# A change to a kernel

A Trainium2 kernel in Tile. Each change is traced through the code before it is run; then its result is given, and at the end why.

## The inputs

From the reference program:

~~~python
D_MODEL = 1024
BATCH = 1
SEQ = 512
DEPTH = 1
N_META = 16
NORM_EPS = 1e-6
ATT_HEADS = 8
ATT_QK_DIM = 64
ATT_V_DIM = 2 * ATT_QK_DIM
ATT_QK_WIDTH = ATT_HEADS * 2 * ATT_QK_DIM
ATT_WIDTH = ATT_HEADS * ATT_V_DIM
Q_BLOCK = 128
DN_HEADS = 8
DN_K_DIM = 128
DN_V_DIM = 128
DN_KEY_WIDTH = DN_HEADS * DN_K_DIM
DN_WIDTH = DN_HEADS * DN_V_DIM
DN_CONV = 4
DN_CONV_CH = 2 * DN_KEY_WIDTH + DN_WIDTH
DN_CHUNK = 64
IN_SIZES = (ATT_QK_WIDTH, ATT_QK_WIDTH, ATT_WIDTH, ATT_WIDTH,
            DN_KEY_WIDTH, DN_KEY_WIDTH, DN_WIDTH, DN_WIDTH, DN_HEADS, DN_HEADS,
            D_MODEL, D_MODEL)
IN_DIM = sum(IN_SIZES)
kernel_name = 'hybrid_diffattn_gdn_block'
_drawn_inputs = setup_inputs
def setup_inputs(seed: int = 0) -> dict:
    key = jax.random.key(seed)
    ks = jax.random.split(key, 20)
    nrm = jax.random.normal
    dt = jnp.exp(jax.random.uniform(ks[8], (DEPTH, DN_HEADS)) * (math.log(0.1) - math.log(0.001))
                 + math.log(0.001))
    return {
        'x': nrm(ks[0], (BATCH, SEQ, D_MODEL), jnp.float32),
        'meta_tokens': nrm(ks[1], (N_META, D_MODEL), jnp.float32),
        'norm_w': 1.0 + 0.02 * nrm(ks[2], (DEPTH, D_MODEL), jnp.float32),
        'w_in': nrm(ks[3], (DEPTH, D_MODEL, IN_DIM), jnp.float32) * D_MODEL ** -0.5,
        'lambda_q1': 0.1 * nrm(ks[4], (DEPTH, ATT_QK_DIM), jnp.float32),
        'lambda_k1': 0.1 * nrm(ks[5], (DEPTH, ATT_QK_DIM), jnp.float32),
        'lambda_q2': 0.1 * nrm(ks[6], (DEPTH, ATT_QK_DIM), jnp.float32),
        'lambda_k2': 0.1 * nrm(ks[7], (DEPTH, ATT_QK_DIM), jnp.float32),
        'attn_norm_w': 1.0 + 0.02 * nrm(ks[9], (DEPTH, ATT_V_DIM), jnp.float32),
        'conv_w': nrm(ks[10], (DEPTH, DN_CONV, DN_CONV_CH), jnp.float32) * DN_CONV ** -0.5,
        'a_log': jnp.log(jax.random.uniform(ks[11], (DEPTH, DN_HEADS), jnp.float32, 1.0, 16.0)),
        'dt_bias': dt + jnp.log(-jnp.expm1(-dt)),
        'dn_norm_w': 1.0 + 0.02 * nrm(ks[12], (DEPTH, DN_V_DIM), jnp.float32),
        'w_branch_attn': nrm(ks[13], (DEPTH, ATT_WIDTH, D_MODEL), jnp.float32) * ATT_WIDTH ** -0.5,
        'w_branch_delta': nrm(ks[14], (DEPTH, DN_WIDTH, D_MODEL), jnp.float32) * DN_WIDTH ** -0.5,
        'w_out': nrm(ks[15], (DEPTH, D_MODEL, D_MODEL), jnp.float32) * D_MODEL ** -0.5,
        'final_norm_w': 1.0 + 0.02 * nrm(ks[16], (D_MODEL,), jnp.float32),
    }
def setup_inputs(seed=0):
    import zlib
    import numpy as np
    out = dict(_drawn_inputs(seed))
    spreads = {}
    factors = {'norm_w': 3.842,
     'lambda_k1': 7.321,
     'lambda_q2': 7.785,
     'lambda_k2': 2.936,
     'attn_norm_w': 8.0,
     'dn_norm_w': 8.0,
     'final_norm_w': 2.856}
    for name, (base, spread) in spreads.items():
        noise = np.random.default_rng([zlib.crc32(name.encode()), seed]).standard_normal(out[name].shape)
        drawn = base * np.exp(spread * noise) if base else spread * noise
        out[name] = __import__('jax').numpy.asarray(drawn.astype(out[name].dtype))
    for name, factor in factors.items():
        out[name] = (out[name] * factor).astype(out[name].dtype)
    return out
~~~

## The kernel

This version passes the check below. Parts that the changes do not touch are left out, as marked.

~~~python
from contextlib import ExitStack
import numpy as np
import concourse.bass as bass
import concourse.tile as tile
from concourse import mybir
from concourse.masks import make_identity
from concourse._compat import with_exitstack
F32 = mybir.dt.float32
F32R = mybir.dt.float32r
BF16 = mybir.dt.bfloat16
AF = mybir.ActivationFunctionType
ALU = mybir.AluOpType
AX = mybir.AxisListType
PSUM = bass.MemoryType.PSUM
P = 128
D = 1024
KB = D // P
NM = 16
SEQ = 512
L = NM + SEQ
H = 8
NC = SEQ // P
# ... lines 23 to 26 left out
def dense_order():
# ... lines 28 to 36 left out
    for c in range(KB):
        order += [("ga", c), ("ya", c)]
# ... lines 39 to 55 stand in the diff
    def here(self):
        if self.arrival:
            return self.arrival, SP
        return (self.end, self.engine) if self.engine else (self.task.time, self.task.src)
    def spawn(self, gen, rank=None):
        time, src = self.here() if self.task else (0.0, SP)
        self.tasks.append(Task(gen, self.task.rank if rank is None else rank, time, src))
# ... lines 63 to 68 stand in the diff
            self.free[engine] += ns
        else:
# ... lines 71 to 78 left out
        self.task, self.engine, self.end, self.arrival = task, engine, begin, 0.0
        task.want = next(task.gen, None)
        task.time, task.src = self.here()
# ... lines 82 to 85 left out
        self.task = self.engine = None
    def wait(self, task, since):
        task.time, task.src = max((task.time, task.src), since)
        self.resume(task, None, 0.0)
    def settle(self):
        moved = True
        while moved:
            moved = False
# ... lines 94 to 101 stand in the diff
                elif task.want in self.events:
                    self.wait(task, self.events[task.want])
                else:
                    continue
# ... lines 106 to 125 left out
class Engine:
    def __init__(self, plan, name, real):
        self.plan, self.name, self.real = plan, name, real
# ... lines 129 to 137 left out
    def time(self, op, args, kw):
# ... lines 139 to 157 left out
        if self.name == ACT:
            return (51 if op == "copy" and psum else 94) + n / 1.2 + 50 * scalar + 93 * ("accum_out" in kw)
# ... lines 160 to 163 left out
            return 300 + 164 * n
        return 100 + n / 1.1
# ... lines 166 to 172 stand in the diff
    ET = mybir.EngineType
    ctx.enter_context(tc.manual_schedule(engines={ET.PE, ET.DVE, ET.Activation, ET.Pool, ET.SP}))
# ... lines 175 to 177 left out
    def mk(pl, shape, dt, tag, bufs=None):
        uid[0] += 1
        kw = {} if bufs is None else {"bufs": bufs}
        return pl.tile(shape, dt, tag=tag, name=f"{tag}_{uid[0]}", **kw)
    cst, hnp, wp = pool("cst"), pool("hnp"), pool("wp")
    ps = pool("ps", space=PSUM)
    sctx, dctx, actx = ExitStack(), ExitStack(), ExitStack()
    sp = sctx.enter_context(tc.tile_pool(name="sp", bufs=1, side="right"))
# ... lines 186 to 203 stand in the diff
        return cst.tile(shape, dt, tag=name, name=name)
    ticks = {}
    def tick(event, n):
        ticks[event] = ticks.get(event, 0) + 1
        if ticks[event] == n:
            done(event)
    nwb = mk(sp, [P, D], F32, "nwb")
    A.dma_start(out=nwb, in_=prow[:, 1296:2320].broadcast_to([P, D]))
    plan.events["nwb"] = plan.arrival, SP
    mt = mk(sp, [P, 2 * P], F32, "mt")
    A.dma_start(out=mt, in_=meta)
    plan.events["x0"] = plan.arrival, SP
    plan.free.update({ACT: 3800.0, DVE: 1000.0, POOL: 2100.0})
    ident = const([P, P], F32, "ident")
# ... lines 218 to 222 left out
    same = mk(sp, [P, NM], F32, "same")
# ... lines 224 to 233 left out
    wA, wD, nlam = (const([P, 1], F32, n) for n in ("wA", "wD", "nlam"))
    def constants():
        yield DVE
        V.tensor_reduce(out=same, in_=ident.rearrange("p (k t) -> p t k", t=NM), axis=AX.X, op=ALU.add)
        yield DVE
        V.tensor_copy(out=samb, in_=same.unsqueeze(1).broadcast_to([P, KB, NM]))
# ... lines 240 to 257 left out
        V.tensor_copy(out=identb, in_=ident)
        yield DVE
        V.tensor_scalar(out=amask, in0=lower, scalar1=-1.0, scalar2=-NEG, op0=ALU.add, op1=ALU.mult)
        yield DVE
        V.tensor_tensor(out=upm, in0=blk16, in1=upper[0:32, 0:32], op=ALU.mult)
# ... lines 263 to 266 left out
        V.tensor_copy(out=rep16[:, 0:16], in_=ident[0:16, 0:16])
        V.tensor_copy(out=rep16[:, 16:32], in_=ident[0:16, 0:16])
# ... lines 269 to 271 left out
        V.tensor_scalar_mul(out=wA, in0=pc[:, 104:105], scalar1=0.5 * (1.0 - LAM_INIT))
        V.tensor_scalar_mul(out=wD, in0=pc[:, 105:106], scalar1=0.5)
# ... lines 274 to 276 left out
        V.tensor_tensor(out=lt, in0=pl4[:, :, 0, :], in1=pl4[:, :, 1, :], op=ALU.mult)
        ls, le = mk(sp, [P, 2], F32, "ls"), mk(sp, [P, 2], F32, "le")
        yield DVE
        V.tensor_reduce(out=ls, in_=lt, axis=AX.X, op=ALU.add)
        yield ACT
        A.activation(out=le, in_=ls, func=AF.Exp)
        yield DVE
        V.tensor_tensor(out=nlam, in0=le[:, 1:2], in1=le[:, 0:1], op=ALU.subtract)
        yield DVE
        V.tensor_scalar_add(out=nlam, in0=nlam, scalar1=-LAM_INIT)
        done("const")
    weights = {}
    def split(n, raw):
        if n < len(ORDER):
            kind, pl = "w", wp
        else:
            kind, pl = "wo", None
# ... lines 294 to 298 left out
        A.copy(out=wh, in_=raw)
        yield DVE
        wl = mk(pl, [P, D], F32R, f"{kind}l", SLOTS[kind])
        V.tensor_tensor(out=wl, in0=raw, in1=wh.bitcast(F32), op=ALU.subtract)
# ... lines 303 to 305 left out
    def load_weights(n):
        yield ("raw",)
        yield SP
        raw = slot(wp, [P, D], F32, "raw")
# ... lines 310 to 332 left out
    def normalise(n):
        yield f"x{n}"
        w = P if n == 0 else D
        ss, rs, dg = (mk(sp, [P, k], F32, t, 3) for k, t in ((1, "ss"), (1, "rs"), (P, "dg")))
        yield ACT
        A.activation(out=mk(sp, [P, D], F32, "sq", 1)[:, :w], in_=xt[n], func=AF.Square, accum_out=ss)
# ... lines 339 to 344 left out
        src = ss
        if n == 0:
# ... lines 347 to 351 left out
            src = pt[:, 0:1]
        yield DVE
        V.tensor_scalar(out=ss, in0=src, scalar1=1.0 / D, scalar2=EPS, op0=ALU.mult, op1=ALU.add)
# ... lines 355 to 357 left out
        G.tensor_tensor(out=rs, in0=ss, in1=mhalf[:, 0:1], op=ALU.pow)
        yield DVE
        V.tensor_scalar_mul(out=dg, in0=ident, scalar1=rs)
        yield f"xw{n}"
        def part(pt, dst):
            yield ACT
# ... lines 364 to 370 stand in the diff
            yield PE
            pt = bank("pat")
            if n == 0:
                T.matmul(pt[:, 0:P], xt[0], dg, start=True, stop=True)
                pt = pt[:, 0:P].rearrange("p (k t) -> p k t", t=NM)
                dst = (slice(None), slice(0, KB), slice(0, NM))
            else:
# ... lines 378 to 380 left out
                dst = (slice(None), slice(4 * hf, 4 * hf + 4), slice(NM + P * (n - 1), NM + P * n))
# ... lines 382 to 387 left out
    gc, egc, negegc, egl, edl = (const([P, 4, 8], F32, n) for n in ("gc", "egc", "negegc", "egl", "edl"))
# ... lines 389 to 392 left out
    def gates():
# ... lines 394 to 396 left out
        A.copy(out=wbs[0], in_=wbr)
        yield DVE
        V.tensor_tensor(out=wbs[1], in0=wbr, in1=wbs[0].bitcast(F32), op=ALU.subtract)
        bdT = mk(sp, [16, L], F32, "bdT")
        for t0, nn in FULL:
            for e in ("hn0", "hn1", "hn2") if t0 == 0 else ("hn3", "hn4"):
                yield e
            yield ("pat",)
            pt = None
            for k in range(KB):
                yield PE
                pt = pt if k else bank("pat")
                for m, (i, j) in enumerate(PASSES):
                    T.matmul(pt[0:16, :nn], wbs[i][:, k, :], hn[j][:, k, t0:t0 + nn],
# ... lines 411 to 417 stand in the diff
        bd = mk(sp, [P, 5, 16], F32, "bd")
        for n in range(5):
            t0 = NM + P * n if n < 4 else 0
            T.transpose(pt[:, 16 * n:16 * n + 16], bdT[:, t0:t0 + P], ident[0:16, 0:16])
        yield DVE
        V.tensor_copy(out=bd, in_=pt[:, 0:80].rearrange("p (n c) -> p n c", c=16))
# ... lines 424 to 432 left out
        A.activation(out=ea, in_=pr[:, 256:264], func=AF.Exp)
# ... lines 434 to 452 left out
        V.tensor_tensor(out=z, in0=bd[:, :, 8:16], in1=pr[:, 264:272].unsqueeze(1).broadcast_to([P, 5, 8]), op=ALU.add)
        yield DVE
        V.scalar_tensor_tensor(out=ab, in0=z, scalar=-1.0, in1=z, op0=ALU.mult, op1=ALU.max)
        yield ACT
        A.activation(out=u1, in_=ab, func=AF.Exp, scale=-1.0)
        yield DVE
        V.tensor_scalar_add(out=s1, in0=u1, scalar1=2.0)
        yield DVE
        V.reciprocal(out=s1, in_=s1)
        yield DVE
        V.tensor_tensor(out=s1, in0=s1, in1=u1, op=ALU.mult)
        yield DVE
        V.tensor_tensor(out=s2, in0=s1, in1=s1, op=ALU.mult)
        yield DVE
        V.tensor_scalar_mul(out=pp, in0=s2, scalar1=1.0 / 17)
# ... lines 468 to 471 left out
        V.scalar_tensor_tensor(out=pp, in0=pp, scalar=1.0, in1=s1, op0=ALU.add, op1=ALU.mult)
        yield DVE
        V.tensor_scalar_max(out=z, in0=z, scalar1=0.0)
        yield DVE
        V.scalar_tensor_tensor(out=z, in0=pp, scalar=2.0, in1=z, op0=ALU.mult, op1=ALU.add)
        yield DVE
        V.scalar_tensor_tensor(out=g, in0=z, scalar=-1.0, in1=ea.unsqueeze(1).broadcast_to([P, 5, 8]), op0=ALU.mult,
                               op1=ALU.mult)
# ... lines 480 to 482 left out
        V.tensor_copy(out=mv[:, 0, :], in_=g[0:16, 4, :])
        V.tensor_copy(out=mv[:, 1, :], in_=beta[0:16, 4, :])
# ... lines 485 to 488 left out
        pt = bank("pdl")
# ... lines 490 to 493 left out
        V.tensor_copy(out=flat(gc), in_=pt[:, 0:32])
# ... lines 495 to 521 left out
        V.tensor_tensor(out=msel, in0=pt[0:32, 64:80].rearrange("p (x h) -> p x h", h=2),
                        in1=hsel.unsqueeze(1).broadcast_to([32, 8, 2]), op=ALU.mult)
        tick("pt", 2)
        yield DVE
        V.tensor_reduce(out=mgb, in_=msel, axis=AX.X, op=ALU.add)
# ... lines 527 to 529 left out
        V.tensor_tensor(out=mr, in0=upm.unsqueeze(1).broadcast_to([32, 4, 32]),
                        in1=mg.unsqueeze(2).broadcast_to([32, 4, 32]), op=ALU.mult)
# ... lines 532 to 537 left out
        V.tensor_copy(out=mgc, in_=p3[0:32, 0:4])
        yield DVE
        V.tensor_tensor(out=medl, in0=p3[0:32, 4:8], in1=mgc, op=ALU.subtract)
        give("pdl", p3)
        yield ACT
        A.activation(out=medl, in_=medl, func=AF.Exp)
# ... lines 544 to 549 left out
        V.tensor_tensor(out=Em, in0=p3[0:32, 0:128].rearrange("p (g i) -> p g i", i=32),
                        in1=mgc.unsqueeze(2).broadcast_to([32, 4, 32]), op=ALU.subtract)
        give("pdl", p3)
        yield ACT
        A.activation(out=Em, in_=Em, func=AF.Exp)
# ... lines 555 to 559 left out
        late["ap"] = actx.enter_context(tc.tile_pool(name="ap", bufs=1, side="right"))
        done("ap")
    od = [rp.tile([P, SEQ], F32, tag=f"od{h}", name=f"od{h}") for h in range(H)]
    oa = [rp.tile([P, SEQ], F32, tag=f"oa{h}", name=f"oa{h}") for h in range(H)]
    pair, att = {}, {}
    def chunk(c, o=NM):
        return slice(o + P * c, o + P * (c + 1))
    def conv_silu(banks, chan, t_lo, dst_tag, tags=("pd", "pd")):
        n = L - t_lo
        yield ("xp",)
        xp = slot(dp, [P, L + 3], F32, "xp")
        if t_lo == 0:
            yield POOL
            G.memset(xp[:, 0:3], 0.0)
        for (pd, t0, w), tag in zip(banks, tags):
# ... lines 575 to 581 stand in the diff
        yield ACT
        A.activation(out=y, in_=xp[:, 3 + t_lo:3 + L], func=AF.Copy, scale=convw[:, chan, 3:4])
        for j in (2, 1, 0):
            yield DVE
            V.scalar_tensor_tensor(out=y, in0=xp[:, j + t_lo:j + L], scalar=convw[:, chan, j:j + 1], in1=y,
                                   op0=ALU.mult, op1=ALU.add)
        th = xp[:, :n]
        yield ACT
        A.activation(out=th, in_=y, func=AF.Tanh, scale=0.5)
        dst = y
        if dst_tag:
            yield (dst_tag,)
            dst = slot(dp, [P, n], F32, dst_tag)
        yield DVE
        V.scalar_tensor_tensor(out=dst, in0=th, scalar=1.0, in1=y, op0=ALU.add, op1=ALU.mult)
        give("xp")
        return dst, y
    def after_dk(h, banks, tags=("pd", "pd")):
# ... lines 600 to 608 left out
        A.activation(out=sq, in_=q, func=AF.Square)
        pair["q", h] = q, sq
        done(f"dq{h}")
    def after_gate(h, banks, dst, event):
        pd = banks[0][0]
        yield ("gth",)
        yield ACT
        th = slot(late["ap"], [P, SEQ], F32, "gth")
# ... lines 617 to 623 stand in the diff
        pd = banks[0][0]
        yield ("aq",)
        q = slot(late["ap"], [P, 2, SEQ], F32R, "aq")
        for m, hi in enumerate((slice(0, 64), slice(64, 128))):
            lo = slice(64, 128) if m == 0 else slice(0, 64)
            yield ACT
# ... lines 630 to 636 stand in the diff
        yield ("ak",)
        k = slot(late["ap"], [P, 2, 2, L], F32R, "ak")
        for m, r in enumerate((slice(0, 64), slice(64, 128))):
            for pd, t0, w in banks:
                yield ACT
                A.copy(out=k[r, m, 0, t0:t0 + w], in_=pd[r])
                yield DVE
# ... lines 644 to 650 stand in the diff
                G.dma_start(out=k[o, m], in_=k[r, m])
                tick(f"ak{h}", 2)
            spawn(move())
        att["k", h] = k
    def after_av(h, banks):
        yield ("vT",)
        vT = slot(late["ap"], [P, L], F32, "vT")
# ... lines 658 to 664 stand in the diff
            yield ("pat",)
            yield PE
            pt = bank("pat").rearrange("p (n d) -> p n d", d=P)
            for n in range(nn):
# ... lines 669 to 675 stand in the diff
    kt_, s_, sd_, vs_, qe_ = 0, 1, 2, 3, 4
    def delta_pair(gi):
        hs = (2 * gi, 2 * gi + 1)
        E_, name = {}, lambda t: f"{t}/{gi}"
        kd, vr, at, mt = {}, {}, {}, {}
# ... lines 681 to 684 left out
        sc = slot(dp, [P, 2, 4, 8], F32, "sc")
        yield ("km",)
        km, vm = slot(dp, [P, 32], F32, "km"), mk(dp, [P, 32], F32, "vm", SLOTS["km"])
# ... lines 688 to 704 left out
        def keys(i):
# ... lines 706 to 708 left out
            def head():
                yield POOL
                G.tensor_copy(out=km[:, 16 * i:16 * i + 16], in_=k[:, 0:NM])
                tick(name("km"), 2)
            spawn(head())
# ... lines 714 to 736 stand in the diff
                yield DVE
                V.tensor_scalar_mul(out=t4[:, :, vs_], in0=t4[:, :, kt_], scalar1=0.25)
                yield POOL
                G.tensor_tensor(out=t4[:, :, vs_], in0=t4[:, :, vs_], in1=phalf[:, 0:4], op=ALU.pow)
# ... lines 741 to 750 left out
        def values(i):
# ... lines 752 to 756 left out
            tick(name("vm"), 2)
# ... lines 758 to 778 stand in the diff
            yield f"dk{h}"
            k = pair["k", h]
            q, sq = pair["q", h]
            def norms():
                yield ("pdl",)
                yield PE
                pt = bank("pdl")
# ... lines 786 to 788 left out
                V.tensor_scalar(out=sc[:, i, :, qe_], in0=pt[:, 0:4], scalar1=128 * EPS, scalar2=128 * EPS * 4e-6,
                                op0=ALU.mult, op1=ALU.add)
# ... lines 791 to 793 left out
            yield f"E{h}"
            yield f"s{h}"
            yield ("MT",)
# ... lines 797 to 817 stand in the diff
            for b in range(4):
                def put(b=b):
                    yield SP
                    S.dma_start(
                        out=scr[16 * i:16 * i + 16].rearrange("(c b) j i -> b j c i", b=4)[b],
                        in_=mt[i][32 * b:32 * b + 32, :, 32 * b:32 * b + 32])
# ... lines 824 to 923 left out
        TT = slot(dp, [P, 8, P], F32, "TT")
        t64 = mk(dp, [P, 8, 64], F32, "t64", 1)
        xs = mk(dp, [P, 8, 32], F32, "xs", 1)
# ... lines 927 to 965 left out
        V.transpose(out=tdt.rearrange("p x j -> p (x j)"), in_=td.rearrange("p x j -> p (x j)"))
        done(name("tdt"))
        sl = [slice(32 * b, 32 * b + 32) for b in range(4)]
        def diagonal():
            yield name("clear")
            yield name("tdt")
            for b in (1, 0, 3, 2):
                yield ACT
                A.copy(out=TT[sl[b], :, sl[b]], in_=tdt[sl[b]])
                done(name(f"diag{b}"))
            yield ACT
            A.copy(out=t64[0:32, :, 0:32], in_=td[0:32])
            yield ACT
            A.copy(out=t64[32:64, :, 32:64], in_=td[32:64])
# ... lines 980 to 1030 stand in the diff
            V.tensor_copy(out=t64[64:128, 4 * i:4 * i + 4], in_=px[64:128])
# ... lines 1032 to 1038 stand in the diff
            V.tensor_scalar_mul(out=TT[0:64, 4 * i:4 * i + 4, 64:128], in0=py[0:64], scalar1=-1.0)
            give("pdl", py)
            done(f"T{hs[i]}")
        def steps(i):
            h = hs[i]
            yield f"T{h}"
            yield name("state")
            yield f"v{h}"
            yield f"sd{h}"
# ... lines 1048 to 1127 stand in the diff
            yield f"qe{h}"
            sq, co = vr[i], mk(dp, [P, NC], F32, "co", 2)
            yield ACT
            A.activation(out=sq, in_=o, func=AF.Square)
            yield DVE
            V.tensor_reduce(out=co, in_=sq, axis=AX.X, op=ALU.add)
            give("vr")
            yield DVE
            V.scalar_tensor_tensor(out=co, in0=co, scalar=1.0 / P, in1=sc[:, i, :, qe_], op0=ALU.mult, op1=ALU.add)
            yield POOL
            G.tensor_tensor(out=co, in0=co, in1=mhalf[:, 0:4], op=ALU.pow)
# ... lines 1139 to 1159 stand in the diff
            spawn(steps(i))
        yield name("TT")
        give("TT")
        yield name("delta")
        give("sc")
        tick("delta", H // 2)
    def attention(h):
# ... lines 1167 to 1177 left out
        def combine(i, st, es):
# ... lines 1179 to 1196 left out
            dst = pT[:, 0:i + 1, :].rearrange("p n q -> p (n q)")
            if i % 2:
                yield ACT
                A.copy(out=dst, in_=pt[:, :w])
            else:
                yield DVE
                V.tensor_copy(out=dst, in_=pt[:, :w])
            if i < NC - 1:
# ... lines 1205 to 1211 stand in the diff
                yield PE
                T.transpose(po[0:16, P:2 * P], es[0][:, N - 16:N], ident)
                give("e")
                yield ACT
                A.copy(out=pT[0:16, 4, :], in_=po[0:16, P:2 * P])
            yield PE
            for n in range(i + 2):
                r = slice(0, P) if n <= i else slice(0, 16)
                T.matmul(po[:, 0:P], pT[r, n if n <= i else 4, :], vs[r, n, :], start=n == 0, stop=n == i + 1)
# ... lines 1221 to 1227 stand in the diff
            yield ("e",)
            yield ("e",)
            st = mk(ap, [P, 8], F32, "ast", 3)
            es = [mk(ap, [P, L], F32, "e", SLOTS["e"])[:, :N] for _ in range(2)]
            sums = (l0[:, i:i + 1], st[:, 4:5])
            if N <= 512:
                yield ("psc",)
                yield PE
                sc = bank("psc")
# ... lines 1237 to 1242 left out
                for m in range(2):
                    yield ACT
                    A.activation(out=es[m], in_=sc[:, m, :N], func=AF.Exp, bias=st[:, 2 + m:3 + m], scale=0.125,
                                 accum_out=sums[m])
                give("psc")
            else:
                w = N // 2
                for m in range(2):
                    yield ("psc",)
                    yield PE
                    sc = bank("psc")
# ... lines 1254 to 1270 left out
        ss = mk(ap, [P, NC], F32, "ass", 2)
        yield ACT
        A.activation(out=sq, in_=o, func=AF.Square)
        yield DVE
        V.tensor_reduce(out=ss, in_=sq, axis=AX.X, op=ALU.add)
        give("e")
        yield DVE
        V.tensor_tensor(out=l0, in0=l0, in1=l0, op=ALU.mult)
        yield DVE
        V.tensor_scalar_mul(out=l0, in0=l0, scalar1=EPS)
        yield DVE
        V.scalar_tensor_tensor(out=ss, in0=ss, scalar=1.0 / P, in1=l0, op0=ALU.mult, op1=ALU.add)
# ... lines 1283 to 1285 left out
        V.tensor_tensor(out=o, in0=o, in1=ss.unsqueeze(2).broadcast_to([P, NC, P]), op=ALU.mult)
        yield f"az{h}"
        yield ("pat",)
        yield PE
        pt = bank("pat")
        for c in range(NC):
# ... lines 1292 to 1298 stand in the diff
    def again(tag, dt=F32):
        uid[0] += 1
        return rp.tile([P, SEQ], dt, tag=tag, name=f"{tag}_{uid[0]}")
    AFTER = dict(dk=after_dk, dv=after_dv, dq=after_dq, aq=after_aq, ak=after_ak, av=after_av)
    parts, th_, m1, mg = {}, {}, {}, {}
    def branch(h, of, name):
# ... lines 1305 to 1307 left out
        hi, lo = (mk(late["fp"], [P, SEQ], F32R, t, SLOTS["br"]) for t in ("brH", "brL"))
        yield ACT
        A.copy(out=hi, in_=of[h])
        yield DVE
        V.tensor_tensor(out=lo, in0=of[h], in1=hi.bitcast(F32), op=ALU.subtract)
# ... lines 1313 to 1324 stand in the diff
        if name == "yd":
# ... lines 1326 to 1337 stand in the diff
        hi, lo = again(f"oa{c}", F32R), mk(late["fp"], [P, SEQ], F32R, "mgL", KB)
        yield ACT
        A.copy(out=hi, in_=m1[c])
        yield DVE
        V.tensor_tensor(out=lo, in0=m1[c], in1=hi.bitcast(F32), op=ALU.subtract)
        mg[c] = hi, lo
        done(f"mg{c}")
# ... lines 1345 to 1353 stand in the diff
            for n in range(2):
                yield f"w{n}"
                for m, (i, j) in enumerate(PASSES):
                    for k in range(KB):
                        yield PE
                        T.matmul(dst[n][hb][:, c0:c0 + nn], weights[n][i][:, k * P:(k + 1) * P], hn[j][:, k, t0:t0 + nn],
# ... lines 1360 to 1365 left out
    def dense():
        yield from first_products()
        for n, (name, i) in list(enumerate(ORDER))[2:]:
# ... lines 1369 to 1373 left out
            banks = []
# ... lines 1375 to 1402 left out
        for hf in range(2):
            for tb in range(NC):
# ... lines 1405 to 1407 left out
                for k in range(KB):
# ... lines 1409 to 1416 left out
                    if tb == NC - 1 and k % 2:
                        give("wo")
                spawn(finish(hf, tb, pd, tag, fin[tb], fnw, xr), 1)
    def finish(hf, tb, pd, tag, ssq, fnw, xr):
        gp = late["gp"]
        t = xr[hf, tb]
# ... lines 1423 to 1429 stand in the diff
        give("th")
# ... lines 1431 to 1434 left out
        V.tensor_tensor(out=s, in0=ssq[:, 0:1], in1=ssq[:, 1:2], op=ALU.add)
        yield DVE
        V.tensor_scalar(out=s, in0=s, scalar1=1.0 / D, scalar2=EPS, op0=ALU.mult, op1=ALU.add)
# ... lines 1438 to 1478 left out
    for task, rank in ((loads(), 0), (constants(), 5), (gates(), 0), (deltas(), 0), (branches(), 1), (pools(), 0), (dense(), 4)):
# ... lines 1480 to 1509 left out
def kernel(**inputs):
# ... lines 1511 to 1514 left out
    for name, a in layout(inputs).items():
        a = np.ascontiguousarray(a)
        arrays[f"in_{name}_dram"] = a
        args.append(nc.dram_tensor(f"in_{name}_dram", a.shape, mybir.dt.from_np(a.dtype), kind="ExternalInput").ap())
    args.append(nc.dram_tensor("out_0_dram", (SEQ, D), F32, kind="ExternalOutput").ap())
# ... lines 1520 to 1523 left out
~~~

## The check

Each version is built for the chip and then run in the instruction-level simulator with its race detector on. The run must end, and the outputs must be finite and agree with the reference within bounds. A version can fail by a data race, a semaphore race, a deadlock, NaN or inf, wrong values, a read of memory that it has not written, or a refusal by the build. The simulator fills memory that was never written with NaN and refuses most reads of bytes that still belong to an earlier tile. Tile gives a tile its slot at its first write; tiles of one tag take their slots in the order in which the code first writes them, while other ready work may be reordered; a deadlock over slots is found when the kernel is built.

## Change 1, to the kernel above

~~~diff
--- before.py
+++ after.py
@@ -39,17 +39,21 @@
     return order
 ORDER = dense_order()
 PASSES = ((0, 0), (0, 1), (1, 0))
+BANKS = dict(pd=2, pat=2, pdl=3)
+ALL_BANKS = 6
 PE, DVE, ACT, POOL, SP = "PE", "DVE", "ACT", "POOL", "SP"
-SLOTS = dict(raw=3, w=2, wo=4, pd=2, psc=1, pat=2, pdl=4, xp=2, y=2, kT=2, qT=2, ktd=2, vr=2, E=2, AT=2, MT=2, sc=2, km=1,
+SLOTS = dict(raw=3, w=2, wo=4, psc=1, xp=2, y=2, kT=2, qT=2, ktd=2, vr=2, E=2, AT=2, MT=2, sc=2, km=1,
              ts=1, msub=1, TT=1, gth=1, aq=2, ak=1, vT=1, vs=1, e=4, pT=2, ao=1, br=8, th=2)
 class Task:
     def __init__(self, gen, rank, time, src):
         self.gen, self.rank, self.time, self.src, self.want, self.slot = gen, rank, time, src, (), 0
 class Plan:
     HOP = {PE: 200, DVE: 130, ACT: 140, POOL: 90, SP: 0}
-    def __init__(self, slots):
+    def __init__(self, slots, kinds, banks):
         self.free = dict.fromkeys((PE, DVE, ACT, POOL, SP), 0.0)
         self.slots = {k: [(0.0, SP, i) for i in range(n)] for k, n in slots.items()}
+        self.slots["bank"] = [(0.0, SP, i) for i in range(banks)]
+        self.kinds = dict(kinds)
         self.events, self.tasks = {}, []
         self.task, self.engine, self.end, self.arrival = None, None, 0.0, 0.0
         self.dma = self.hwdge = 0.0
@@ -63,6 +67,9 @@
     def done(self, event):
         self.events[event] = self.here()
     def give(self, slots, which=0):
+        if slots in self.kinds:
+            self.kinds[slots] += 1
+            slots = "bank"
         self.slots[slots].append((*self.here(), which))
     def spend(self, engine, ns):
         if self.task is None:
@@ -94,8 +101,13 @@
             for task in sorted(self.tasks, key=lambda t: t.rank):
                 if task.want == ():
                     self.wait(task, (0.0, SP))
-                elif isinstance(task.want, tuple) and self.slots[task.want[0]]:
-                    free = self.slots[task.want[0]]
+                elif isinstance(task.want, tuple):
+                    kind = task.want[0]
+                    free = self.slots["bank" if kind in self.kinds else kind]
+                    if not free or self.kinds.get(kind) == 0:
+                        continue
+                    if kind in self.kinds:
+                        self.kinds[kind] -= 1
                     free.sort()
                     *since, task.slot = free.pop(0)
                     self.wait(task, tuple(since))
@@ -166,7 +178,7 @@
 @with_exitstack
 def hybrid_block(ctx: ExitStack, tc: tile.TileContext, x, meta, wblk, wbd, wout, pcol, prow, out):
     nc = tc.nc
-    plan = Plan(SLOTS)
+    plan = Plan(SLOTS, BANKS, ALL_BANKS)
     T, V, A, G, S = (Engine(plan, n, e) for n, e in
                      ((PE, nc.tensor), (DVE, nc.vector), (ACT, nc.scalar), (POOL, nc.gpsimd), (SP, nc.sync)))
     spawn, done = plan.spawn, plan.done
@@ -186,18 +198,12 @@
     rp = pool("rp")
     dp = dctx.enter_context(tc.tile_pool(name="dp", bufs=1))
     late = {}
-    halves = [mk(ps, [P, 512], F32, "pdl", 2) for _ in range(SLOTS["pdl"] // 2)]
-    def bank(tag):
-        if tag == "pdl":
-            n = plan.task.slot
-            return halves[n // 2][:, n % 2 * 256:n % 2 * 256 + 256]
-        return mk(ps, [P, 2, 512] if tag == "psc" else [P, 512], F32, tag, SLOTS[tag])
+    banks_ = [mk(ps, [P, 512], F32, f"bank{n}") for n in range(ALL_BANKS)]
+    names_ = [b.tensor.name for b in banks_]
+    def bank(kind):
+        return mk(ps, [P, 2, 512], F32, kind, SLOTS[kind]) if kind == "psc" else banks_[plan.task.slot]
     def give(kind, at=None):
-        if kind == "pdl":
-            n = [h.tensor.name if hasattr(h, "tensor") else h.name for h in halves].index(at.tensor.name)
-            plan.give(kind, 2 * n + (at.offset % 512 >= 256))
-        else:
-            plan.give(kind)
+        plan.give(kind, names_.index(at.tensor.name) if kind in BANKS else 0)
     def slot(pl, shape, dt, tag):
         return mk(pl, shape, dt, tag, SLOTS[tag])
     def const(shape, dt, name):
@@ -364,7 +370,7 @@
             A.copy(out=hn[0][dst], in_=pt)
             yield DVE
             V.tensor_tensor(out=hn[1][dst], in0=pt, in1=hn[0][dst].bitcast(F32), op=ALU.subtract)
-            give("pat")
+            give("pat", pt)
             tick(f"hn{n}", 1 if n == 0 else 2)
         for hf in range(1 if n == 0 else 2):
             yield ("pat",)
@@ -411,7 +417,7 @@
                              start=k == 0 and m == 0, stop=k == KB - 1 and m == 2)
             yield DVE
             V.tensor_copy(out=bdT[:, t0:t0 + nn], in_=pt[0:16, :nn])
-            give("pat")
+            give("pat", pt)
         yield ("pdl",)
         yield PE
         pt = bank("pdl")
@@ -575,7 +581,7 @@
             yield ACT
             A.copy(out=xp[:, 3 + t0:3 + t0 + w], in_=pd)
             if tag:
-                give(tag)
+                give(tag, pd)
         yield ("y",)
         yt = slot(dp, [P, L], F32, "y")
         y = yt[:, :n]
@@ -617,7 +623,7 @@
         A.activation(out=th, in_=pd, func=AF.Tanh, scale=0.5)
         yield DVE
         V.scalar_tensor_tensor(out=dst, in0=th, scalar=1.0, in1=pd, op0=ALU.add, op1=ALU.mult)
-        give("pd")
+        give("pd", pd)
         give("gth")
         done(event)
     def after_aq(h, banks):
@@ -630,7 +636,7 @@
             A.copy(out=q[hi, m, :], in_=pd[hi])
             yield DVE
             V.tensor_tensor(out=q[lo, m, :], in0=pd[hi], in1=q[hi, m, :].bitcast(F32), op=ALU.subtract)
-        give("pd")
+        give("pd", pd)
         att["q", h] = q
         done(f"aq{h}")
     def after_ak(h, banks):
@@ -644,7 +650,7 @@
                 V.tensor_tensor(out=k[r, m, 1, t0:t0 + w], in0=pd[r], in1=k[r, m, 0, t0:t0 + w].bitcast(F32),
                                 op=ALU.subtract)
                 if m == 1:
-                    give("pd")
+                    give("pd", pd)
             o = slice(64, 128) if m == 0 else slice(0, 64)
             def move(o=o, r=r, m=m):
                 yield POOL
@@ -658,7 +664,7 @@
         for pd, t0, w in banks:
             yield ACT
             A.copy(out=vT[:, t0:t0 + w], in_=pd)
-            give("pd")
+            give("pd", pd)
         yield ("vs",)
         vs = slot(late["ap"], [P, 5, P], F32, "vs")
         for n0, nn, w in ((0, 4, P), (4, 1, 16)):
@@ -669,7 +675,7 @@
                 T.transpose(pt[0:w, n, :], vT[:, (n0 + n) * P:(n0 + n) * P + w], ident)
             yield ACT
             A.copy(out=vs[0:w, n0:n0 + nn, :], in_=pt[0:w, 0:nn, :])
-            give("pat")
+            give("pat", pt)
         give("vT")
         att["v", h] = vs
         done(f"av{h}")
@@ -714,23 +720,19 @@
             yield ("ktd",)
             kd[i] = slot(dp, [P, NC, P], F32, "ktd")
             t4 = sc[:, i, :, :]
-            for c2 in (0, 2):
-                yield ("pdl",)
-                yield PE
-                pt = bank("pdl").rearrange("p (c d) -> p c d", d=P)
-                for c in range(2):
-                    T.transpose(pt[:, c, :], k[:, chunk(c2 + c)], ident)
-                def evac(c2=c2, pt=pt):
-                    yield ACT
-                    A.copy(out=kd[i][:, c2:c2 + 2, :], in_=pt)
-                    give("pdl", pt)
-                    for c in (c2, c2 + 1):
-                        yield ACT
-                        A.activation(out=mk(dp, [P, P], F32, "sqk", 1), in_=kd[i][:, c, :], func=AF.Square,
-                                     accum_out=t4[:, c, kt_:kt_ + 1])
-                    tick(f"ss{h}", 2)
-                spawn(evac())
-            yield f"ss{h}"
+            yield ("pdl",)
+            yield PE
+            pt = bank("pdl").rearrange("p (c d) -> p c d", d=P)
+            for c in range(NC):
+                T.transpose(pt[:, c, :], k[:, chunk(c)], ident)
+            yield ACT
+            A.copy(out=kd[i], in_=pt)
+            give("pdl", pt)
+            done(f"kd{h}")
+            for c in range(NC):
+                yield ACT
+                A.activation(out=mk(dp, [P, P], F32, "sqk", 1), in_=kd[i][:, c, :], func=AF.Square,
+                             accum_out=t4[:, c, kt_:kt_ + 1])
             yield DVE
             V.tensor_scalar_add(out=t4[:, :, kt_], in0=t4[:, :, kt_], scalar1=4e-6)
             def root():
@@ -758,21 +760,16 @@
             yield ("vr",)
             vr[i] = slot(dp, [P, NC, P], F32, "vr")
             yield f"vs{h}"
-            for c2 in (0, 2):
-                yield ("pdl",)
-                yield PE
-                pt = bank("pdl").rearrange("p (c d) -> p c d", d=P)
-                for c in range(2):
-                    T.transpose(pt[:, c, :], v[:, chunk(c2 + c)], ident)
-                def evac(c2=c2, pt=pt):
-                    yield DVE
-                    V.tensor_tensor(out=vr[i][:, c2:c2 + 2, :], in0=pt,
-                                    in1=sc[:, i, c2:c2 + 2, vs_].unsqueeze(2).broadcast_to([P, 2, P]), op=ALU.mult)
-                    give("pdl", pt)
-                    tick(f"v{h}", 2)
-                spawn(evac())
-            yield f"v{h}"
+            yield ("pdl",)
+            yield PE
+            pt = bank("pdl").rearrange("p (c d) -> p c d", d=P)
+            for c in range(NC):
+                T.transpose(pt[:, c, :], v[:, chunk(c)], ident)
             give("y")
+            yield DVE
+            V.tensor_tensor(out=vr[i], in0=pt, in1=sc[:, i, :, vs_].unsqueeze(2).broadcast_to([P, NC, P]), op=ALU.mult)
+            give("pdl", pt)
+            done(f"v{h}")
         def products(i):
             h = hs[i]
             yield f"dq{h}"
@@ -797,21 +794,23 @@
             mt[i] = slot(dp, [P, NC, P], F32, "MT")
             yield ("AT",)
             at[i] = slot(dp, [P, NC, P], F32, "AT")
-            for c in range(NC):
+            for c2 in range(0, NC, 2):
                 yield ("pdl",)
                 yield PE
-                pg = bank("pdl")
-                T.matmul(pg[:, 0:P], k[:, chunk(c)], k[:, chunk(c)], start=True, stop=True)
-                T.matmul(pg[:, P:2 * P], k[:, chunk(c)], q[:, chunk(c, 0)], start=True, stop=True)
-                def evac(c=c, pg=pg):
+                pg = bank("pdl").rearrange("p (c x) -> p c x", x=2 * P)
+                for c in (c2, c2 + 1):
+                    T.matmul(pg[:, c - c2, 0:P], k[:, chunk(c)], k[:, chunk(c)], start=True, stop=True)
+                    T.matmul(pg[:, c - c2, P:2 * P], k[:, chunk(c)], q[:, chunk(c, 0)], start=True, stop=True)
+                def evac(c2=c2, pg=pg):
+                    for c in (c2, c2 + 1):
+                        yield DVE
+                        V.scalar_tensor_tensor(out=mt[i][:, c, :], in0=pg[:, c - c2, 0:P], scalar=sc[:, i, c, s_:s_ + 1],
+                                               in1=E_[i][:, c, :], op0=ALU.mult, op1=ALU.mult)
+                    tick(f"m{h}", 2)
                     yield DVE
-                    V.scalar_tensor_tensor(out=mt[i][:, c, :], in0=pg[:, 0:P], scalar=sc[:, i, c, s_:s_ + 1],
-                                           in1=E_[i][:, c, :], op0=ALU.mult, op1=ALU.mult)
-                    tick(f"m{h}", NC)
-                    yield DVE
-                    V.tensor_tensor(out=at[i][:, c, :], in0=pg[:, P:2 * P], in1=E_[i][:, c, :], op=ALU.mult)
+                    V.tensor_tensor(out=at[i][:, c2:c2 + 2, :], in0=pg[:, :, P:2 * P], in1=E_[i][:, c2:c2 + 2, :], op=ALU.mult)
                     give("pdl", pg)
-                    tick(f"a{h}", NC)
+                    tick(f"a{h}", 2)
                 spawn(evac())
             spawn(norms())
             yield f"m{h}"
@@ -980,51 +979,50 @@
             done(name("t64"))
         spawn(diagonal())
         yield ("pdl",)
-        px = None
+        yield PE
+        px = bank("pdl")
         for b in (1, 3):
-            yield PE
-            px = px or bank("pdl")
             for x_ in range(8):
                 T.matmul(px[sl[b], 32 * x_:32 * x_ + 32], mt[x_ // 4][sl[b - 1], x_ % 4, sl[b]], td[sl[b - 1], x_, :],
                          start=True, stop=True)
-            def evac(b=b, px=px):
-                dst, src = xs[sl[b]], px[sl[b]].rearrange("p (x j) -> p x j", j=32)
+        for b in (1, 3):
+            def evac(b=b):
+                dst, src = xs[sl[b]], px[sl[b], 0:256].rearrange("p (x j) -> p x j", j=32)
                 if b == 1:
                     yield DVE
                     V.tensor_copy(out=dst, in_=src)
                 else:
                     yield ACT
                     A.copy(out=dst, in_=src)
-                done(name(f"xs{b}"))
                 tick(name("px"), 2)
             spawn(evac())
         yield name("px")
         give("pdl", px)
         yield name("t64")
+        yield ("pdl",)
+        yield PE
+        pb = bank("pdl")
+        py = pb.rearrange("p (s x j) -> p s x j", s=2, j=32)
         for b in (1, 3):
-            yield ("pdl",)
-            yield PE
-            py = bank("pdl").rearrange("p (x j) -> p x j", j=32)
             for x_ in range(8):
-                T.matmul(py[sl[b - 1], x_, :], xs[sl[b], x_, :], TT[sl[b], x_, sl[b]], start=True, stop=True)
+                T.matmul(py[sl[b - 1], 0, x_, :], xs[sl[b], x_, :], TT[sl[b], x_, sl[b]], start=True, stop=True)
                 if b == 1:
-                    T.matmul(py[sl[b], x_, :], TT[sl[b], x_, sl[b]], xs[sl[b], x_, :], start=True, stop=True)
-            def evac(b=b, py=py):
-                if b == 1:
-                    yield DVE
-                    V.tensor_scalar_mul(out=t64[32:64, :, 0:32], in0=py[32:64], scalar1=-1.0)
-                    done(name("low"))
-                yield ACT
-                A.mul(TT[sl[b - 1], :, sl[b]], py[sl[b - 1]], -1.0)
-                give("pdl", py)
-                tick(name("up"), 2)
-            spawn(evac())
-        yield name("low")
-        yield name("up")
+                    T.matmul(py[sl[b], 1, x_, :], TT[sl[b], x_, sl[b]], xs[sl[b], x_, :], start=True, stop=True)
+        def low():
+            yield DVE
+            V.tensor_scalar_mul(out=t64[32:64, :, 0:32], in0=py[32:64, 1], scalar1=-1.0)
+            tick(name("levels"), 2)
+        spawn(low())
+        for b in (1, 3):
+            yield ACT
+            A.mul(TT[sl[b - 1], :, sl[b]], py[sl[b - 1], 0], -1.0)
+        tick(name("levels"), 2)
+        yield name("levels")
+        give("pdl", pb)
         def square(i):
             yield ("pdl",)
             yield PE
-            px = bank("pdl").rearrange("p (x j) -> p x j", j=64)
+            px = bank("pdl")[:, 0:256].rearrange("p (x j) -> p x j", j=64)
             for c in range(NC):
                 T.matmul(px[64:128, c, :], mt[i][0:64, c, 64:128], t64[0:64, 4 * i + c, :], start=True, stop=True)
             yield DVE
@@ -1032,7 +1030,7 @@
             give("pdl", px)
             yield ("pdl",)
             yield PE
-            py = bank("pdl").rearrange("p (x j) -> p x j", j=64)
+            py = bank("pdl")[:, 0:256].rearrange("p (x j) -> p x j", j=64)
             for c in range(NC):
                 T.matmul(py[0:64, c, :], t64[64:128, 4 * i + c, :], TT[64:128, 4 * i + c, 64:128], start=True, stop=True)
             yield DVE
@@ -1048,80 +1046,58 @@
             k, (q, _), o = pair["k", h], pair["q", h], mt[i]
             state = S_[i]
             for c in range(NC):
+                ev = f"{h}/{c}"
                 yield ("pdl",)
                 yield PE
                 pk = bank("pdl")
                 T.matmul(pk[:, 0:P], k[:, chunk(c)], state, start=True, stop=True)
-                t = {}
-                def rhs(c=c, pk=pk, t=t):
-                    yield DVE
-                    t["v"] = mk(dp, [P, P], F32, "vin", 2)
-                    V.scalar_tensor_tensor(out=t["v"], in0=pk[:, 0:P], scalar=negegc[:, c, h:h + 1], in1=vr[i][:, c, :],
-                                           op0=ALU.mult, op1=ALU.add)
-                    done(f"vin{h}/{c}")
-                    tick(f"pk{h}/{c}", 2)
-                spawn(rhs())
-                yield PE
                 T.matmul(pk[:, P:2 * P], q[:, chunk(c, 0)], state, start=True, stop=True)
                 if c == NC - 1:
                     give("kT")
                     give("qT")
-                def carry(c=c, pk=pk, t=t):
+                t = {}
+                def carry(c=c, pk=pk, t=t, ev=ev):
                     yield ACT
-                    t["q"] = mk(dp, [P, P], F32, "qs", 2)
+                    t["q"] = mk(dp, [P, P], F32, "qs", 4)
                     A.activation(out=t["q"], in_=pk[:, P:2 * P], func=AF.Copy, scale=egc[:, c, h:h + 1])
-                    done(f"qs{h}/{c}")
-                    tick(f"pk{h}/{c}", 2)
-                    yield f"pk{h}/{c}"
-                    give("pdl", pk)
+                    done(f"qs{ev}")
                 spawn(carry())
-                yield f"vin{h}/{c}"
-                yield ("pdl",)
+                yield DVE
+                vin = mk(dp, [P, P], F32, "vin", 2)
+                V.scalar_tensor_tensor(out=vin, in0=pk[:, 0:P], scalar=negegc[:, c, h:h + 1], in1=vr[i][:, c, :],
+                                       op0=ALU.mult, op1=ALU.add)
+                yield f"qs{ev}"
                 yield PE
-                pw = bank("pdl")
-                T.matmul(pw[:, 0:P], TT[:, 4 * i + c, :], t["v"], start=True, stop=True)
+                T.matmul(pk[:, 0:P], TT[:, 4 * i + c, :], vin, start=True, stop=True)
                 if c == NC - 1:
                     tick(name("TT"), 2)
-                def scaled(c=c, pw=pw, t=t):
+                def scaled(c=c, pk=pk, t=t, ev=ev):
                     yield ACT
                     t["u"] = mk(dp, [P, P], F32, "u", 2)
-                    A.activation(out=t["u"], in_=pw[:, 0:P], func=AF.Copy, scale=sc[:, i, c, s_:s_ + 1])
-                    done(f"u{h}/{c}")
-                    tick(f"pw{h}/{c}", 2)
+                    A.activation(out=t["u"], in_=pk[:, 0:P], func=AF.Copy, scale=sc[:, i, c, s_:s_ + 1])
+                    done(f"u{ev}")
                 spawn(scaled())
                 if c < NC - 1:
                     yield DVE
                     ud = mk(dp, [P, P], F32, "ud", 2)
-                    V.tensor_scalar_mul(out=ud, in0=pw[:, 0:P], scalar1=sc[:, i, c, sd_:sd_ + 1])
-                tick(f"pw{h}/{c}", 2)
-                def free(c=c, pw=pw):
-                    yield f"pw{h}/{c}"
-                    give("pdl", pw)
-                spawn(free())
-                yield ("pdl",)
-                po = bank("pdl")
+                    V.tensor_scalar_mul(out=ud, in0=pk[:, 0:P], scalar1=sc[:, i, c, sd_:sd_ + 1])
+                yield f"u{ev}"
+                yield PE
                 if c < NC - 1:
-                    yield PE
-                    T.matmul(po[:, P:2 * P], kd[i][:, c, :], ud, start=True, stop=True)
-                def output(c=c, po=po, t=t):
-                    yield f"u{h}/{c}"
-                    yield PE
-                    T.matmul(po[:, 0:P], at[i][:, c, :], t["u"], start=True, stop=True)
-                    yield f"qs{h}/{c}"
-                    yield DVE
-                    V.tensor_tensor(out=o[:, c, :], in0=po[:, 0:P], in1=t["q"], op=ALU.add)
-                    tick(f"po{h}/{c}", 2)
-                    tick(f"o{h}", NC)
-                    yield f"po{h}/{c}"
-                    give("pdl", po)
-                spawn(output())
+                    T.matmul(pk[:, P:2 * P], kd[i][:, c, :], ud, start=True, stop=True)
+                T.matmul(pk[:, 0:P], at[i][:, c, :], t["u"], start=True, stop=True)
                 if c < NC - 1:
                     yield DVE
                     new = mk(dp, [P, P], F32, "S", 4)
-                    V.scalar_tensor_tensor(out=new, in0=state, scalar=egl[:, c, h:h + 1], in1=po[:, P:2 * P],
+                    V.scalar_tensor_tensor(out=new, in0=state, scalar=egl[:, c, h:h + 1], in1=pk[:, P:2 * P],
                                            op0=ALU.mult, op1=ALU.add)
                     state = new
-                tick(f"po{h}/{c}", 2)
+                def output(c=c, pk=pk, t=t):
+                    yield DVE
+                    V.tensor_tensor(out=o[:, c, :], in0=pk[:, 0:P], in1=t["q"], op=ALU.add)
+                    give("pdl", pk)
+                    tick(f"o{h}", NC)
+                spawn(output())
             yield f"o{h}"
             give("AT")
             give("ktd")
@@ -1139,21 +1115,16 @@
             yield DVE
             V.tensor_tensor(out=o, in0=o, in1=co.unsqueeze(2).broadcast_to([P, NC, P]), op=ALU.mult)
             yield f"dz{h}"
-            for c2 in (0, 2):
-                yield ("pdl",)
-                yield PE
-                pt = bank("pdl")
-                for c in range(2):
-                    T.transpose(pt[:, c * P:(c + 1) * P], o[:, c2 + c, :], ident)
-                def evac(c2=c2, pt=pt):
-                    yield DVE
-                    part = od[h][:, c2 * P:c2 * P + 2 * P]
-                    V.scalar_tensor_tensor(out=part, in0=pt, scalar=wD, in1=part, op0=ALU.mult, op1=ALU.mult)
-                    give("pdl", pt)
-                    tick(f"od{h}", 2)
-                spawn(evac())
-            yield f"od{h}"
+            yield ("pdl",)
+            yield PE
+            pt = bank("pdl")
+            for c in range(NC):
+                T.transpose(pt[:, c * P:(c + 1) * P], o[:, c, :], ident)
             give("MT")
+            yield DVE
+            V.scalar_tensor_tensor(out=od[h], in0=pt, scalar=wD, in1=od[h], op0=ALU.mult, op1=ALU.mult)
+            give("pdl", pt)
+            done(f"od{h}")
             tick(name("delta"), 2)
         for i in range(2):
             spawn(square(i))
@@ -1205,7 +1176,7 @@
                 give("e")
                 yield ACT
                 A.copy(out=pT[0:16, 4, :], in_=pt[0:16, w:w + P])
-            give("pat")
+            give("pat", pt)
             yield ("pat",)
             po = bank("pat")
             if i == NC - 1:
@@ -1221,7 +1192,7 @@
             give("pT")
             yield ACT
             A.copy(out=o[:, i, :], in_=po[:, 0:P])
-            give("pat")
+            give("pat", po)
             tick(f"ao{h}", NC)
         for i in range(NC):
             N = NM + P * (i + 1)
@@ -1292,7 +1263,7 @@
             T.transpose(pt[:, c * P:(c + 1) * P], o[:, c, :], ident)
         yield DVE
         V.scalar_tensor_tensor(out=oa[h], in0=pt, scalar=wA, in1=oa[h], op0=ALU.mult, op1=ALU.mult)
-        give("pat")
+        give("pat", pt)
         give("ao")
         done(f"oa{h}")
         tick("att", H)
@@ -1313,12 +1284,13 @@
         parts[name, h] = hi, lo
         done(f"{name}/{h}")
     def after_sigmoid(c, banks):
+        pd = banks[0][0]
         yield "fp"
         yield ("th",)
         yield ACT
         th = slot(late["fp"], [P, SEQ], F32, "th")
-        A.activation(out=th, in_=banks[0][0], func=AF.Tanh, scale=0.5)
-        give("pd")
+        A.activation(out=th, in_=pd, func=AF.Tanh, scale=0.5)
+        give("pd", pd)
         th_[c] = th
     def after_branch(name, c, banks):
         pd, th = banks[0][0], th_[c]
@@ -1326,12 +1298,12 @@
             m1[c] = again(f"od{c}")
             yield DVE
             V.scalar_tensor_tensor(out=m1[c], in0=th, scalar=1.0, in1=pd, op0=ALU.add, op1=ALU.mult)
-            give("pd")
+            give("pd", pd)
             give("th")
             return
         yield DVE
         V.scalar_tensor_tensor(out=th, in0=th, scalar=1.0, in1=pd, op0=ALU.add, op1=ALU.mult)
-        give("pd")
+        give("pd", pd)
         yield DVE
         V.tensor_tensor(out=m1[c], in0=m1[c], in1=th, op=ALU.add)
         give("th")
@@ -1345,9 +1317,10 @@
     def first_products():
         yield ("psc",)
         sc = bank("psc")
-        yield ("pd",)
-        yield ("pd",)
-        dst = [(bank("pd"), bank("pd")), (sc[:, 0, :], sc[:, 1, :])]
+        dst = [[], (sc[:, 0, :], sc[:, 1, :])]
+        for _ in range(2):
+            yield ("pd",)
+            dst[0].append(bank("pd"))
         for t0, nn, hb, c0, ev in ((0, 144, 0, 0, ("hn0", "hn1")), (144, 128, 0, 144, ("hn2",)), (272, 256, 1, 0, ("hn3", "hn4"))):
             for e in ev:
                 yield e
@@ -1423,7 +1396,7 @@
         yield f"xr{hf}{tb}"
         yield DVE
         V.scalar_tensor_tensor(out=t, in0=pd, scalar=0.5, in1=t, op0=ALU.mult, op1=ALU.add)
-        give(tag)
+        give(tag, pd)
         yield ("th",)
         yield ACT
         A.activation(out=slot(late["fp"], [P, SEQ], F32, "th"), in_=t, func=AF.Square, accum_out=ssq[:, hf:hf + 1])
~~~

### Trace

1. Diff hunks in order.
   - `BANKS`, `ALL_BANKS`: pd, pat and pdl leave `SLOTS` and share 6 banks under caps 2/2/3.
   - `Plan`, `give`, `settle`: per-kind count plus a common "bank" list.
   - `bank`/`give`: `halves` becomes six persistent `[P, 512]` tiles `bank0..5`. psc keeps `[P, 2, 512]`.
   - Every `give("pd"|"pat")` gains its AP.
   - keys, values, final transpose: one bank of four 128-column transposes.
   - products: two chunks per bank.
   - px/py: merged banks. square: `[:, 0:256]`.
   - steps: one bank `pk` per chunk, with qs bufs 2→4.
   - first_products: acquire, then `bank`, twice.

2. PSUM space. Six tiles of 512 fp32 are 2 KiB each, so 6 banks. psc is 4 KiB with `psc=1`, so 2 banks. The sum is 8 of 8, equal to the old 2+2+2+2. Each `bank{n}` has its own tag, so no rotation joins them.

3. `settle`. For `("pd",)`, kind is "pd" and `free` is the "bank" list. An empty list or a zero count gives `continue`; otherwise the count drops by one and `task.slot` takes the index. For `("xp",)`, `self.kinds.get(kind)` is None, not 0, so the old path holds. `give` adds the count back and appends `which`. Counts balance if each acquire has one give. The printed pd givers (conv_silu, gate, aq, ak at `m == 1`, av, sigmoid, branch, finish) each do.

4. Can `names_.index(at.tensor.name)` fail? A full bank is now returned as the tile itself, and the removed line guarded with `hasattr(h, "tensor")`. Tiles here are passed straight as operands and take `.rearrange`, `.unsqueeze` and `.bitcast`, as in `ident.rearrange(...)`, so they behave as APs. This is likely sound but not proved by a printed line. Psc halves go through `kind in BANKS` being false, so index 0.

5. Is `task.slot` still the right one when `bank` is called? first_products formerly took two slots before two `bank` calls, which would now return one bank twice. The new loop does `yield ("pd",)` then `bank("pd")` each time. combine does `yield ("pat",)` then `bank("pat")`. gates has only `yield PE` between. The acquires in dense are left out.

6. Can the caps (sum 7 over 6 banks) lock the plan? At worst pdl 3 + pat 2 leaves pd one bank while a dense task wants two. In the diff, pdl holders wait only for engines or their own children: `name("px")`, `name("levels")`, `qs{ev}`, `u{ev}`. Printed pat holders wait for engines, and `finish` also for `xr{hf}{tb}`. These drain. With pd 2 + pat 2 held, pdl still has 2, and a chunk of steps now holds only one bank and asks for no second. conv_silu holding pd may wait for xp, whose holder may wait for y. y is given by values after a pdl bank, which is obtainable. No cycle is visible.

7. keys. c=0..3 transposes fill columns 0–511 of `pt`, and `A.copy(out=kd[i], in_=pt)` is `[P,4,128]` on both sides. The squares write `t4[:, c, kt_]` in the same task before `tensor_scalar_add`, so the removed `ss{h}` wait leaves emission order intact and Tile orders the data. `sqk` is written only by ACT.

8. values. `give("y")` now comes before the multiply. Does anything read `v` later? The multiply reads `pt`, not `v`. `tick(name("vm"), 2)` stands in the body before it, and the four transposes are emitted already. The slot's next writer waits on those reads. Operand shapes are `[P,4,128]` with a stride-0 last dimension.

9. products. c2=0: c=0 writes `pg[:,0,0:128]` and `pg[:,0,128:256]`; c=1 writes `pg[:,1,...]`. c2=2 is alike. All are start/stop singles, so a later `start=True` clears bits, not data, as the Trainium skill's PSUM page states. evac ticks `m{h}` at 2 over two evacs, and `a{h}` likewise. `at[:, c2:c2+2, :]` and `pg[:, :, P:2*P]` are both `[P,2,128]`. The closure binds `c2` and `pg`.

10. px. b=1 writes partitions 32–63 from rows 0–31; b=3 writes 96–127 from rows 64–95. Each quadrant has one row tile, as before in the same bank. Evacuations read `px[sl[b], 0:256]`: 8×32. `xs{b}` has no waiter in the printed stretch.

11. py. `s=2, x=8, j=32` makes 512. b=1 writes quadrant 0 plane 0 and quadrant 1 plane 1, both from rows 32–63; b=3 writes quadrant 2 plane 0 from rows 96–127. The Trainium skill (PSUM) reports collisions for different row tiles in one bank × quadrant; here no quadrant gets two. `TT[sl[3],...]` is written before `t64` is done, since diagonal emits all four copies first. `levels` fires after `low` and both `A.mul`. Only then come `give("pdl", pb)` and the squares, whose read of `t64[32:64, :, 0:32]` follows its writer. `py[32:64, 1]` is written in full.

12. steps, c=0. `pk[:,0:128]` = k·state, `pk[:,128:256]` = q·state. ACT reads the upper part into qs and DVE reads the lower into vin. Do two engines clash on the bank? Both go through one tensor, and Tile serialises same-bank pairs within a tensor. `yield f"qs{ev}"` puts carry's emission before the TT·vin matmul overwrites 0:128. ud and u are emitted before the kd matmul (128:256) and the at matmul (0:128), with `u{ev}` between. DVE then reads 128:256 for `new` and 0:128 for output, and output gives `pk`. Is anything overwritten unread? The q part was read by carry; w was read by scaled and by ud. c=1,2 are alike. At c=3 there is no ud or new, the at matmul writes 0:128, and output reads it.

13. Rotation in steps. A qs tile is live until output, and output also frees `pk`. With pdl capped at 3, at most 3 qs are unread, under 4 slots. vin, ud and u have one outstanding per head: 2 of 2. The next pair cannot start before `TT` is given, after both last vin reads are emitted. S keeps 4, as old and new state per head.

14. qs growth is 2 × 512 B = 1 KiB per partition; the total cannot be formed from printed lines.

15. Final transpose. `give("MT")` follows all reads of `o`. `od[h]` and `pt` are both `[P,512]`, with one PSUM input. `done(f"od{h}")` replaces the two ticks. square's `[:, 0:256]` with j=64 gives x=4, matching `t64[64:128, 4*i:4*i+4]`.

16. Unprinted `bank("pdl")` users now receive 512 columns instead of 256. The unchanged printed ones slice explicitly (`pt[:, 0:32]`, `p3[0:32, 0:128]`), and the left-out ones are unseen.

17. Weighing. No fault is found in the printed lines. The riskiest new access is the reuse of `pk[:, 0:P]` by the TT·vin matmul, closed by `yield f"qs{ev}"` and by vin being emitted before it. What remains is the AP attribute, unseen full-bank users and 1 KiB of SBUF. The forecast is a pass.

Verdict before the run: it passes the check (chance of passing: 79 in 100).

### Result

The version passed the check.

## Why change 1 passed

A near version deadlocked:

~~~text
DeadlockException: Deadlock detected!
Tile qs_277_1935 (needed by I-1936, InstActivation from kernel.py::148) is waiting for a slot of tag 'qs' of pool 'dp' (bufs=2); all of that tag's slots are held by qs_265_1898, qs_268_1907.
Tile raw_301_2095 (needed by I-2096, InstDMACopy from kernel.py::148) is waiting for a slot of tag 'raw' of pool 'wp' (bufs=3); all of that tag's slots are held by raw_230_1607, raw_241_1742, raw_279_1939.
If the tiles on a line above must be live at the same time, raise bufs= for their tag or give some of them another tag.
  line 1493, in kernel: with tile.TileContext(nc) as tc:
~~~

From that version to this one:

~~~diff
--- before.py
+++ after.py
@@ -1059,5 +1059,5 @@
                 def carry(c=c, pk=pk, t=t, ev=ev):
                     yield ACT
-                    t["q"] = mk(dp, [P, P], F32, "qs", 2)
+                    t["q"] = mk(dp, [P, P], F32, "qs", 4)
                     A.activation(out=t["q"], in_=pk[:, P:2 * P], func=AF.Copy, scale=egc[:, c, h:h + 1])
                     done(f"qs{ev}")
~~~

The risk is a `qs` tile whose reader is emitted late. `carry` writes `t["q"]`. Its only reader is the `V.tensor_tensor` in `output`, a spawned task that the plan may place after the next chunk's `carry`.

With two heads running, three `qs` tiles can then be live. `mk(dp, [P, P], F32, "qs", 4)` holds them all.

The count is bounded by the code. Each chunk takes one `pk` before `carry`, and only `output` calls `give("pdl", pk)`, after it emits the read. `BANKS = dict(pd=2, pat=2, pdl=3)` and the test `self.kinds.get(kind) == 0` therefore allow at most three unread `qs`.

The near version differs only in `"qs", 2`. Its message has qs_277_1935, needed by activation I-1936, waiting while qs_265_1898 and qs_268_1907 hold both slots. The message does not name the readers. Likely the read that frees a slot stood on DVE behind work that depends on that activation or on ACT work after it. The raw_301_2095 line is likely a consequence, since the `raw` code is the same in both versions and the single edit removes both waits.

The rule, that a tile waits when all slots of its tag are held, comes from the message.

The trace in hindsight. The forecast was right, and step 13 decided it: "With pdl capped at 3, at most 3 qs are unread, under 4 slots". The recount agrees: one `pk` per chunk, given back only in `output`.

One reason in step 13 is thin: `TT` is ticked before the last `u` is written, so giving `TT` covers the last `vin` reads but does not by itself bound `u` across pairs. One reason in step 17 is also thin: `carry` reads `pk[:, P:2 * P]`, so `yield f"qs{ev}"` guards the later overwrite of that half by the `kd` matmul, and the reuse of `pk[:, 0:P]` is closed by the `vin` read being emitted before it.

Step 4 rested on a guess about `at.tensor.name`. Steps 5, 14 and 16 left unprinted acquires, the SBUF total and unprinted `bank("pdl")` users open. The pass settles these for this build and simulator. A chip run is not run.

To carry over. When a change merges PSUM banks and leaves a tile's last read to a spawned task, count how many such tiles the bank cap lets live at once, over both heads, and compare that with the tag's `bufs`.
